# A change to a kernel

A Trainium2 kernel in raw Bass. Each change is traced through the code before it is run; then its result is given, and at the end why.

## The inputs

From the reference program:

~~~python
D_MODEL = 1024
BATCH = 1
SEQ = 512
DEPTH = 2
DA_HEADS = 4
DA_QK_DIM = 64
DA_V_DIM = 2 * DA_QK_DIM
DA_QK_WIDTH = DA_HEADS * 2 * DA_QK_DIM
DA_WIDTH = DA_HEADS * DA_V_DIM
ROPE_THETA = 500000.0
ROT_DIM = DA_QK_DIM // 4
Q_BLOCK = 128
HG_HEADS = 4
HG_K_DIM = 128
HG_V_DIM = 128
HG_K_WIDTH = HG_HEADS * HG_K_DIM
HG_V_WIDTH = HG_HEADS * HG_V_DIM
HG_CHUNK = 64
FFN_HIDDEN = -(-8 * D_MODEL // (3 * 256)) * 256
NORM_EPS = 1e-6
IN_SIZES = (DA_QK_WIDTH, DA_QK_WIDTH, DA_WIDTH,
            HG_K_WIDTH, HG_K_WIDTH, HG_K_WIDTH, HG_V_WIDTH, HG_V_WIDTH,
            D_MODEL, D_MODEL)
IN_WIDTH = sum(IN_SIZES)
D_MIX = D_MODEL
HEAD_DIM = 64
D_SC = D_MIX // 4
D_ATT = D_MIX // 2
D_CC = D_MIX // 4
N_Q_HEADS = D_ATT // HEAD_DIM
N_KV_HEADS = 2
GQA_GROUP = N_Q_HEADS // N_KV_HEADS
SC_WIDTH = 3
CC_WIDTH = 31
WINDOW = 128
BLOCK = 128
ROPE_THETA_2 = 10000.0
D_FF = 2816
LN_EPS = 1e-5
ALPHA = (2.0 * DEPTH) ** 0.25
BETA = (8.0 * DEPTH) ** -0.25
def setup_inputs(seed=0):
    out = dict(first_inputs(seed))
    for name, value in second_inputs(seed + 1).items():
        if name != "x":
            out[name + "_2"] = value
    return out
def setup_inputs(seed=0):
    import zlib
    import numpy as np
    out = dict(_drawn_inputs(seed))
    spreads = {}
    factors = {'da_norm': 4.342,
     'hg_norm': 6.102,
     'ffn_norm': 2.739,
     'attn_sink_2': 8.0,
     'cc_conv_b_2': 8.0,
     'cc_ln_g_2': 8.0,
     'cc_ln_b_2': 8.0}
    for name, (base, spread) in spreads.items():
        noise = np.random.default_rng([zlib.crc32(name.encode()), seed]).standard_normal(out[name].shape)
        drawn = base * np.exp(spread * noise) if base else spread * noise
        out[name] = __import__('jax').numpy.asarray(drawn.astype(out[name].dtype))
    for name, factor in factors.items():
        out[name] = (out[name] * factor).astype(out[name].dtype)
    return out
~~~

## The kernel

This version passes the check below. Parts that the changes do not touch are left out, as marked.

~~~python
import itertools
import math
from contextlib import ExitStack
import numpy as np
import concourse.bass as bass
from concourse import mybir
F32 = mybir.dt.float32
F32R = mybir.dt.float32r
U8 = mybir.dt.uint8
I32 = mybir.dt.int32
ALU = mybir.AluOpType
ACT = mybir.ActivationFunctionType
AXX = mybir.AxisListType.X
P = 128
D_MODEL = 1024
SEQ = 512
DEPTH = 2
KT = D_MODEL // P
# ... lines 19 to 25 left out
QB = SEQ // P
# ... lines 27 to 54 left out
        gate, head = LAST_GATES[c]
        return T_GATES[gate] + head
    if c < N_HEAD:
        return T_HEAD[c] + h + 1
    return T_GATES[c - N_HEAD] + h
# ... lines 60 to 65 stand in the diff
SIGMOID_CHUNKS = (1, 3)
PAIRS = 16
MIXED = ((2, 4), (3, 5), (10, 11), (12, 13), (14, 15), (6, 7), (8, 9), (0, 1))
MIX_ORDER = (2, 3, 4, 0, 1, 6, 7, 5)
FILLS2 = ((5, 0, 0), (2, 1, 1)) + ((2, 1, 2), (2, 1, 1)) * 7
# ... lines 71 to 84 left out
C2_SINK = C2_CLB + 2
NP2 = C2_SINK + 8
def row(t, i):
    if isinstance(i, int):
        return t[:, i, :]
    return t[:, bass.ds(i, 1), :].rearrange("p a b -> p (a b)")
# ... lines 91 to 100 left out
def build(nc, a_parked, a_x, a_wts, a_par1, a_par2, a_pos, a_c1, a_m1, a_c2, a_out):
    ctx = ExitStack()
    with ctx:
        offset = [(nc.sbuf_base + 31) // 32 * 32]
        def place(name, shape, dt=F32, at=None):
            size = int(np.prod(shape[1:])) * (1 if dt == U8 else 4)
            o = offset[0] if at is None else at
            if at is None:
                offset[0] = o + (size + 31) // 32 * 32
            return nc.alloc_sbuf_tensor_at(name, shape, dt, offset=o)
# ... lines 111 to 113 left out
        h_hi = place("h_hi", [P, KT, SEQ], F32R)
        h_lo = place("h_lo", [P, KT, SEQ], F32R)
# ... lines 116 to 119 left out
        M = place("M", [P, 48, SEQ])
# ... lines 121 to 131 left out
        par2 = place("par2", [P, 2, NP2])
        epsc = place("epsc", [P, 5])
        small = place("small", [P, 72])
        gb = place("gain_and_bias", [P, 2, 3, 32], F32R)
        k_base = offset[0]
        swap1 = place("swap1", [P, P])
        scanm = place("scanm", [P, SEQ])
        lvm = place("lvm", [P, len(LEVELS), P], U8)
        cos1 = place("cos1", [P, SEQ])
# ... lines 141 to 147 stand in the diff
        offset[0] = max(offset[0], k_end1)
        t_base = offset[0]
        n_t = (nc.sbuf_usable_end - t_base) // (2 * KB)
        def tmp(name, i, n=1):
            at = m_base + (N_T + i) * 2 * KB if i < 16 else t_base + (i - 16) * 2 * KB
            assert i + n <= 16 or (i >= 16 and i - 16 + n <= n_t), (name, n_t)
            return place(name, [P, n * SEQ], at=at)
# ... lines 155 to 180 left out
        def tmp2(name, shape):
            t = place(name, shape, at=off2[0])
            off2[0] += (int(np.prod(shape[1:])) * 4 + 31) // 32 * 32
            assert off2[0] <= m_base + 48 * 2 * KB
            return t
        PAD = CC_TAPS // 2
        up = tmp2("cc_padded", [P, 2, SEQ + 2 * PAD])
# ... lines 188 to 195 stand in the diff
        scored = [[tmp2(f"window_scores{j}{i}", [P, 3 * P + 1]) for i in range(2)] for j in range(2)]
        pe2 = [[tmp2(f"window_exps{j}{i}", [P, 3 * P + 1]) for i in range(2)] for j in range(2)]
        pT2 = [[tmp2(f"window_pT{j}{i}", [P, 3 * P]) for i in range(2)] for j in range(2)]
        cc = tmp2("cc_out", [P, 2, SEQ])
# ... lines 200 to 205 left out
        ps = [ctx.enter_context(nc.psum_tensor(f"ps{i}", [P, SEQ], F32)) for i in range(3)]
# ... lines 207 to 223 left out
        def sem(name):
            return ctx.enter_context(nc.semaphore(name))
# ... lines 226 to 236 left out
        s_const2 = sem("const2_loaded")
# ... lines 238 to 240 left out
        s_wlo = sem("w_lo_ready")
        s_used = sem("chunk_used")
        s_bank = sem("bank_taken")
# ... lines 244 to 336 left out
        s_flo = sem("centred_lo_ready")
        s_fold = sem("centred_tile_used")
        s_fst = sem("gain_and_bias_sums_ready")
        s_fg = sem("centred_gate_scaled")
# ... lines 341 to 350 stand in the diff
        q_p = sem("window_exp_ready")
        q_rc = sem("window_sum_inverted")
        q_w = sem("window_weights_ready")
        q_tp = sem("window_weights_transposed")
# ... lines 355 to 364 left out
        q_mlo = sem("mixed_lo_ready")
# ... lines 366 to 392 left out
        def held(t, qb):
            f0, f1 = frame(qb)
            return t[:, 3 * P - (f1 - f0):3 * P]
        @block.sync
        def _(eng):
# ... lines 398 to 410 left out
            for s in range(2):
                eng.wait_ge(s_wlo, 2 + s + 1)
# ... lines 413 to 415 left out
            eng.dma_start(par2[:], a_par2).then_inc(s_const, 16)
            with eng.Fori(2, DEPTH * (CH1 + CH2) // 2 + 1) as pair:
                for s in range(2):
                    src = a_wts[bass.ds(eng.snap(pair * 2 + s), 1)].rearrange("a p n -> p (a n)")
                    eng.wait_ge(s_wlo, pair * 2 + s + 1)
# ... lines 421 to 426 left out
        def _(eng):
# ... lines 428 to 430 left out
            def split_hi(pair, s):
                eng.wait_ge(s_raw[s], (pair + 1) * 16)
                eng.wait_ge(s_used, pair * 2 + s + 1)
# ... lines 434 to 440 left out
            def h_hi_of(version, i, k, gain):
                eng.wait_ge(s_xr, 8 * version + i + 1)
                act(h_hi[:, k, :], x[:, k, :], ACT.Copy, scale=gain(k)).then_inc(s_hhi, 1)
# ... lines 444 to 462 left out
            def gate_up(pair0, f, scaled, folded=None):
                def turn(j, splits=((1, 0), (1, 1)), later=((1, 0), (1, 1)), folded=None):
                    for t in range(2):
# ... lines 466 to 475 left out
                        else:
                            eng.wait_ge(s_used, pair * 2 + 3)
                            act(stg[t][:], ps[2 * t][:], ACT.Silu).then_inc(s_silu, 1)
                        eng.wait_ge(s_hidf, n + 1)
                        act(row(hid_hi, j * 2 + t), stg[t][:], ACT.Copy).then_inc(s_hidh, 1)
# ... lines 481 to 488 left out
            def first_high(k):
                eng.wait_ge(s_x[k], 16)
                act(h_hi[:, k, :], x[:, k, :], ACT.Copy, scale=par(par1, 0, C_AN + k)).then_inc(s_hhi, 1)
            eng.preload_act_table_set("natural_log_exp_and_others")
            for L in range(DEPTH):
                p_proj, p_ab, p_wo, p_gu, p_down = layer1(L)
                if L == 0:
# ... lines 496 to 502 left out
                    eng.wait_ge(s_used, 1)
# ... lines 504 to 550 left out
                def late_high(h):
                    hh = L * HEADS + h
                    eng.wait_ge(g_ot, hh + 1)
                    act(row(ob_hi, h), ob[:], ACT.Copy).then_inc(g_ohi, 1)
# ... lines 555 to 572 left out
                for h in range(HEADS):
# ... lines 574 to 584 left out
                    def scale_first(qb):
                        t = 2 * qb
                        eng.wait_ge(s_rr, hh * 4 + qb + 1)
                        act(pr[t % 4][:], pr[t % 4][:], ACT.Copy, scale=small[:, 48 + t:49 + t]).then_inc(s_ps, 1)
                    def weights_out(qb):
                        eng.wait_ge(s_wTp, hh * 4 + qb + 1)
                        if hh and qb == 0:
                            eng.wait_ge(g_olo, hh)
                        act(cube(wT[:], SEQ)[:, :, qb * P:(qb + 1) * P], cube(ps[2][:]), ACT.Copy).then_inc(s_wT, 1)
# ... lines 594 to 659 left out
                    act(row(oa_hi, h), stg[0][:], ACT.Copy).then_inc(s_ohi, 1)
# ... lines 661 to 673 left out
                def merge(j, end):
                    for s in range(2):
# ... lines 676 to 681 left out
                        act(row(mg_hi, j * 2 + s), stg[s][:], ACT.Copy).then_inc(s_hhi, 1)
                eng.wait_ge(s_bank, L * N_PROJ + N_PROJ + 2)
# ... lines 684 to 688 left out
                next_stage(2 * L + 1, p_wo * 2, IN_ORDER, lambda k: par(par1, L, C_FN + k))
                statistics(2 * L + 1, p_gu)
                gate_up(p_gu, L, True)
                split_pairs(p_down, DOWN_ROWS // 2)
# ... lines 693 to 702 stand in the diff
                def centred(q):
                    k = order[CENTRED[q]]
                    square(s_xc, n * KT + q + 1, q, k)
                    if to_matmul:
                        act(h_hi[:, k, :], x[:, k, :], ACT.Copy, scale=par(par2, L, C2_G[i] + k)).then_inc(s_fhi, 1)
# ... lines 708 to 721 left out
                for j in range(KT + 1):
                    if j < KT:
                        k = order[j]
                        eng.wait_ge(s_xn, n * KT + j + 1)
                        act(x[:, k, :], x[:, k, :], ACT.Identity, scale=par(par2, L, C2_G[i] + k),
                            bias=par(par2, L, C2_B[i] + k)).then_inc(s_xr, 1)
                    if j and to_matmul:
# ... lines 729 to 731 left out
                        else:
                            eng.wait_ge(s_used, c0 + KT + 4)
                        eng.wait_ge(s_xr, 8 * (V2 + n) + j)
                        act(h_hi[:, k, :], x[:, k, :], ACT.Copy).then_inc(s_hhi, 1)
# ... lines 736 to 740 left out
            for L in range(DEPTH):
                act(gb[:, L, :, 0:16], cube(par2[:, L, 0:48], 16), ACT.Copy).then_inc(s_gh, 1)
            for L in range(DEPTH):
# ... lines 744 to 749 left out
                in0, bank0, P0 = p_in * 2, BANK2 + L * N_IN2, L * PAIRS
                def take(n):
                    if n == 1:
                        eng.wait_ge(s_fu, 3 * L + 1)
                        act(row(M, T2_CG), row(M, T2_CG), ACT.Sigmoid, bias=folded_sums[:, 3:4]).then_inc(s_bank, 1)
                        return
                    func = ACT.Sigmoid if n in SIGMOID_CHUNKS else ACT.Copy
                    eng.wait_ge(s_used, in0 + n + 3)
                    act(row(M, IN_TILES[n]), ps[n if n < 4 else n % 2][:], func).then_inc(s_bank, 1)
                def exps(p):
                    j, qb = p % 2, p % QB
                    eng.wait_ge(q_nm, P0 + p + 1)
                    eng.wait_ge(q_sk, L * QB + p // QB + 1)
                    if p >= 2:
                        eng.wait_ge(q_tp, P0 + p - 1)
                    f0, f1 = frame(qb)
# ... lines 766 to 775 left out
                def copy_out(p):
                    j = p % 2
                    f0, f1 = frame(p % QB)
# ... lines 779 to 794 left out
                for p in range(PAIRS + 1):
# ... lines 796 to 802 left out
                    if p == 0:
                        eng.wait_ge(q_vTp, L + 1)
                        act(vt2[:], ps[7][:], ACT.Copy).then_inc(q_vT, 1)
# ... lines 806 to 841 left out
        def _(eng):
# ... lines 843 to 851 left out
            for L in range(DEPTH):
                add_all_squares(2 * L)
                def cosines(h):
                    hh = L * HEADS + h
                    eng.wait_ge(s_bank, projected(L, h, T_K))
# ... lines 857 to 859 left out
                    eng.tensor_tensor(kr[:], row(M, T_K + h), cos1[:], ALU.mult).then_inc(s_rc, 1)
                eng.wait_ge(s_sin, 2)
                cosines(0)
                for h in range(HEADS):
                    hh = L * HEADS + h
                    KK, BE = KKs[h % 2], BEs[h % 2]
                    eng.wait_ge(s_bank, projected(L, h, T_BG))
                    eng.tensor_scalar(row(M, T_BG + h), row(M, T_BG + h), GATE_FLOOR, None, ALU.max).then_inc(g_bc, 1)
# ... lines 868 to 895 left out
            def layer_norm(i, L, order):
                n = 3 * L + i
                eng.wait_ge(s_xp, n * N_PLAIN + N_CENTRE)
                eng.tensor_tensor(sq[0][:], x[:, order[0], :], x[:, order[1], :], ALU.add).then_inc(s_xs, 1)
# ... lines 900 to 915 left out
            for L in range(DEPTH):
                layer_norm(0, L, DOWN_ORDER)
                for t in range(QB):
                    if t or L:
                        eng.wait_ge(q_p, 2 * (L * PAIRS + t * QB))
# ... lines 921 to 928 left out
        def _(eng):
# ... lines 930 to 933 left out
            def split_lo(pair, s):
                eng.wait_ge(s_whi, pair * 2 + s + 1)
                tt(w_lo[:, s].rearrange("p a b -> p (a b)"), raw[:, s, :],
                   w_hi[:, s].rearrange("p a b -> p (a b)").bitcast(F32), ALU.subtract).then_inc(s_wlo, 1)
# ... lines 938 to 943 left out
            def next_stage(c0, order, bank, hv, gain):
                for i, k in enumerate(order):
                    eng.wait_ge(s_used, c0 + i + 3)
                    tt(x[:, k, :], x[:, k, :], bank(k)[:], ALU.add).then_inc(s_xr, 1)
# ... lines 948 to 953 left out
            def gate_up(pair0, f, n_rstd=None, folded=False):
                scaled = n_rstd is not None
                def turn(j, t, splits=((1, 0), (1, 1)), folded=False):
# ... lines 957 to 960 left out
                    eng.wait_ge(s_used, pair * 2 + 4)
# ... lines 962 to 1023 left out
            def angles():
                c1 = 6.28125
                c2 = 2029 / 2 ** 20
# ... lines 1027 to 1037 left out
            for L in range(DEPTH):
# ... lines 1039 to 1105 left out
                def rotate(h):
                    hh = L * HEADS + h
                    eng.wait_ge(s_sw, hh + 1)
                    for i in range(2):
                        tt(rt[i][:], ps[(2, 5)[i]][:], sin1[:], ALU.mult)
                    eng.drain()
                    eng.wait_ge(s_rc, hh + 1)
                    for i, dst in enumerate((qr, kr)):
                        last = tt(dst[:], dst[:], rt[i][:], ALU.add)
                    last.then_inc(s_qk, 1)
# ... lines 1116 to 1183 left out
                for h in range(HEADS):
# ... lines 1185 to 1198 left out
                    def weights(qb):
# ... lines 1200 to 1202 left out
                        stt(w[:], pr[(t + 1) % 4][:], small[:, 49 + t:50 + t], w[:], ALU.mult, ALU.add).then_inc(s_w, 1)
                    def take_fill(c):
                        n = fill_chunk(h, c)
                        eng.wait_ge(s_used, p_proj * 2 + n + 3)
# ... lines 1207 to 1215 left out
                    def keep(i):
                        eng.drain()
                        eng.wait_ge(g_lev, hh * 8 + i + 2)
                        mask = lvm[:, i, :].unsqueeze(1).broadcast_to([P, QB, P])
                        eng.copy_predicated(cube(sT[:]), mask, cube(ps[6 - i % 2][:])).then_inc(g_cp, 1)
                    def level(i):
# ... lines 1222 to 1225 left out
                        tt(blocks(Xb[i % 2], m), blocks(M, m, T_BQ + h), query_side(DEs[i % 2], m), ALU.mult).then_inc(g_X, 1)
# ... lines 1227 to 1236 left out
                    eng.wait_ge(s_bank, projected(L, h, T_BQ))
# ... lines 1238 to 1263 left out
                    tt(cube(DE[:]), tots.unsqueeze(2).broadcast_to([P, 2 * QB, P]), cube(BE[:]), ALU.subtract).then_inc(g_di, 1)
# ... lines 1265 to 1280 left out
                    tt(DE[:, SEQ:], row(M, T_BQ + h), DE[:, SEQ:], ALU.mult).then_inc(g_xi, 1)
# ... lines 1282 to 1313 left out
                    tt(row(oa_lo, h), stg[0][:], row(oa_hi, h).bitcast(F32), ALU.subtract).then_inc(s_olo, 1)
# ... lines 1315 to 1321 left out
                with eng.Fori(0, N_AB // 2) as j:
                    for s in range(2):
                        n = j * 2 + s
                        eng.wait_ge(s_used, (p_ab + j) * 2 + s + 3)
                        eng.wait_ge(s_msig, L * KT + n + 1)
                        tt(stg[s][:], ps[2 * s][:], row(M, j + T_GATES[s]), ALU.mult)
                        tt(stg[2 + s][:], ps[2 * s + 1][:], row(M, j + T_GATES[2 + s]), ALU.mult).then_inc(s_ab, 1)
                        split_lo(p_ab + j + 1, s)
                        eng.drain()
                        tt(stg[s][:], stg[s][:], stg[2 + s][:], ALU.add).then_inc(s_m, 1)
                        eng.wait_ge(s_hhi, (3 * L + 1) * KT + n + 1)
                        tt(row(mg_lo, n), stg[s][:], row(mg_hi, n).bitcast(F32), ALU.subtract).then_inc(s_hlo, 1)
# ... lines 1334 to 1338 left out
            def layer_norm(i, L, c0, order, evacuate, hv, folded_to=()):
# ... lines 1340 to 1353 left out
                def take_folded():
# ... lines 1355 to 1358 left out
                    eng.wait_ge(s_used, c0 + KT + 4)
# ... lines 1360 to 1364 left out
                for j, k in enumerate(order):
# ... lines 1366 to 1369 left out
                    eng.wait_ge(s_used, c0 + j + 3)
# ... lines 1371 to 1419 left out
            for L in range(DEPTH):
                eng.wait_ge(s_gh, L + 1)
                tt(gb[:, L, :, 16:32], cube(par2[:, L, 0:48], 16), gb[:, L, :, 0:16].bitcast(F32), ALU.subtract).then_inc(s_gl, 1)
            for L in range(DEPTH):
                p_gu1, p_down1, p_in, p_out, p_gu2, p_down2 = layer2(L)
                feed_forward(0, L, p_gu1, p_down1, 7 + 3 * L, 2 + 2 * L, None if L else 5, to_mixer)
                in0, bank0, P0 = p_in * 2, BANK2 + L * N_IN2, L * PAIRS
# ... lines 1427 to 1442 left out
                def gated(i):
                    eng.wait_ge(s_bank, bank0 + 2 * i + 4)
# ... lines 1445 to 1450 left out
                def short_input(i):
                    eng.wait_ge(s_bank, bank0 + IN_TILES.index(T2_SH + i) + 3)
# ... lines 1453 to 1455 left out
                def short_tap(i, t):
                    eng.drain()
                    stt(ysc[:, i, :], usc[:, i, t:t + SEQ], par(par2, L, i * SC_TAPS + C2_SW + t), ysc[:, i, :],
                        ALU.mult, ALU.add)
                def short_output(i):
                    eng.drain()
                    eng.wait_ge(s_bank, bank0 + IN_TILES.index(T2_SB + i) + 3)
                    tt(ysc[:, i, :], ysc[:, i, :], row(M, T2_SB + i), ALU.mult).then_inc(q_y, 1)
                def mixed_lo(k, src):
# ... lines 1465 to 1482 stand in the diff
                    eng.wait_ge(q_sc, P0 + p + 1)
                    for i in range(2):
                        eng.tensor_tensor_reduce(held(scored[j][i], p % QB), sc[:, i, f0:f1], band[:, f0:f1], DA_SCALE,
                                                 -3.0e38, ALU.add, ALU.max, high2[j][:, i:i + 1])
# ... lines 1487 to 1496 left out
                ts(sinks2, par2[:, L, C2_SINK:C2_SINK + 8], -1.0, None, ALU.mult)
                gated(0)
                convolve(2)
                split_chunk(in0 + 5)
                gated(1)
# ... lines 1502 to 1513 stand in the diff
                        for n in chunks_done_before(p):
                            split_chunk(in0 + n + 2)
                    if p < PAIRS:
                        masked_max(p)
# ... lines 1518 to 1530 left out
                    if p == PAIRS - 1:
                        eng.wait_ge(q_ccm, L + 1)
                        for i in range(2):
                            stt(cc[:, i, :], ps[6][:], -1.0 / 256, cc[:, i, :], ALU.mult, ALU.add).then_inc(q_ccx, 1)
# ... lines 1535 to 1564 left out
        def _(eng):
            mm = eng.matmul
            def three(out, s, b, hi, lo, start, stop):
                mm(out, w_hi[:, s, b, :], hi, start=start, stop=False, skip_group_check=True)
                mm(out, w_hi[:, s, b, :], lo, start=False, stop=False, skip_group_check=True)
                return mm(out, w_lo[:, s, b, :], hi, start=False, stop=stop, skip_group_check=True)
# ... lines 1571 to 1574 left out
            def first_pair(pair0, banks, split0, order, bank_free, sums, sums_after=0):
                for s in range(2):
# ... lines 1577 to 1579 left out
                    else:
                        eng.wait_ge(s_wlo, pair0 * 2 + s + 3)
                    bank_free(s)
                    for i, k in enumerate(order):
                        if halves and i == CHUNK // 2:
                            eng.wait_ge(s_wlo, pair0 * 2 + s + 3)
# ... lines 1586 to 1590 left out
                    last.then_inc(s_used, 1)
                    if s == sums_after:
                        sums()
            def paced(c, banks, split0, order, lag):
                for i in range(KT + lag):
                    for d, j in ((0, i), (1, i - lag)):
# ... lines 1597 to 1599 left out
                        if j == 0:
                            eng.wait_ge(s_wlo, c + d + 3)
# ... lines 1602 to 1605 left out
                        if j == KT - 1:
                            last.then_inc(s_used, 1)
            def stats(n):
# ... lines 1609 to 1611 left out
                mm(ps[7][:], ones[:], squared[KT - 1][:], start=False, stop=True).then_inc(s_squ, 1)
            def gate_up(pair0, f, first, folded=False):
                def turn(j, t):
                    pair = pair0 + j * 2 + t
                    eng.wait_ge(s_pair, f * FT + j * 2 + t + 1)
                    for s in range(2):
                        eng.wait_ge(s_wlo, pair * 2 + s + 3)
                        chunk(ps[2 * t + s][:], s).then_inc(s_used, 1)
# ... lines 1620 to 1626 left out
            def down(pair0, f, centre=None):
                eng.wait_ge(s_pair, FT * (f + 1) + 1)
                def turn(j, first):
                    for s in range(2):
                        eng.wait_ge(s_wlo, (pair0 + j) * 2 + s + 3)
                        hi, lo = row(hid_hi, j * 2 + s), row(hid_lo, j * 2 + s)
# ... lines 1633 to 1636 left out
                        last.then_inc(s_used, 1)
# ... lines 1638 to 1642 left out
                for i, n in enumerate(DOWN_ORDER):
                    s = i % 2
                    eng.wait_ge(s_wlo, pair0 * 2 + DOWN_ROWS + i + 3)
# ... lines 1646 to 1650 left out
                    last.then_inc(s_used, 1)
# ... lines 1652 to 1658 left out
            for L in range(DEPTH):
# ... lines 1660 to 1669 left out
                mm(ps[6][:, 0:2], ones[:], small[:, 34:36], start=True, stop=True).then_inc(s_lamp, 1)
                for s in range(2):
                    eng.wait_ge(s_wlo, (p_proj + 1) * 2 + s + 3)
                    chunk(ps[2 + s][:], s).then_inc(s_used, 1)
                def swap(h):
                    hh = L * HEADS + h
                    eng.wait_ge(s_bank, projected(L, h, T_K))
# ... lines 1677 to 1680 left out
                    mm(ps[5][:], swap1[:], row(M, T_K + h), start=True, stop=True).then_inc(s_sw, 1)
                def late_sum(h):
                    hh = L * HEADS + h
                    eng.wait_ge(g_osq, hh + 1)
                    mm(ps[6][:], ones[:], ob[:], start=True, stop=True).then_inc(g_ost, 1)
                if L == 0:
                    eng.wait_ge(s_ident, 32)
                for n in range(4, N_HEAD):
                    s = n % 2
                    eng.wait_ge(s_wlo, p_proj * 2 + n + 3)
                    eng.wait_ge(s_bank, L * N_PROJ + n + 1)
                    chunk(ps[s][:], s).then_inc(s_used, 1)
                    if n == 5:
                        swap(0)
                for h in range(HEADS):
# ... lines 1696 to 1698 left out
                    def fill(steps):
                        for _ in range(steps):
# ... lines 1701 to 1703 left out
                            if k == 0:
                                eng.wait_ge(s_wlo, p_proj * 2 + n + 3)
                                eng.wait_ge(s_bank, L * N_PROJ + n + 1)
                            last = three(ps[s][:], s, k, h_hi[:, k, :], h_lo[:, k, :], k == 0, k == KT - 1)
                            if k == KT - 1:
                                last.then_inc(s_used, 1)
                    def scores(qb):
                        if qb:
                            eng.wait_ge(s_p, hh * 8 + 2 * qb)
                        for i in range(2):
                            lo = 64 * i
# ... lines 1715 to 1717 left out
                    def turn_weights(qb):
                        eng.wait_ge(s_w, hh * 4 + qb + 1)
                        if qb >= 1:
                            eng.wait_ge(s_wT, hh * 4 + qb)
                        transpose4(ps[2][:], pr[2 * qb % 4][:]).then_inc(s_wTp, 1)
# ... lines 1723 to 1739 left out
                    eng.wait_ge(s_bank, projected(L, h, T_BQ))
# ... lines 1741 to 1748 left out
                    transpose4(ps[2][:], row(M, T_V + h)).then_inc(s_vTp, 1)
# ... lines 1750 to 1757 left out
                    eng.wait_ge(s_bank, projected(L, h, T_BG))
                    transpose4(ps[7][:], row(M, T_BI + h)).then_inc(g_vTp, 1)
# ... lines 1760 to 1806 left out
                    mm(sc[:, 1, :], ones[:], osq[:], start=True, stop=True).then_inc(s_ost, 1)
# ... lines 1808 to 1827 left out
                for s in range(2):
                    eng.wait_ge(s_wlo, p_ab * 2 + s + 3)
                    eng.wait_ge(s_ab, L * N_AB + s + 1)
                    eng.wait_ge(s_bank, L * N_PROJ + N_PROJ + 1)
# ... lines 1832 to 1835 left out
                for s in range(2):
                    chunk(ps[2 * s + 1][:], s, n=4, b0=4, hi=ob_hi, lo=ob_lo).then_inc(s_used, 1)
                with eng.Fori(1, N_AB // 2) as j:
                    for s in range(2):
                        eng.wait_ge(s_wlo, (p_ab + j) * 2 + s + 3)
                        eng.wait_ge(s_ab, L * N_AB + j * 2 + s + 1)
                        chunk(ps[2 * s][:], s, n=4, b0=0, hi=oa_hi, lo=oa_lo)
                        chunk(ps[2 * s + 1][:], s, n=4, b0=4, hi=ob_hi, lo=ob_lo).then_inc(s_used, 1)
                merged0 = 8 * (3 * L + 1)
                for n in range(N_WO):
                    s = n % 2
                    eng.wait_ge(s_wlo, p_wo * 2 + n + 3)
# ... lines 1848 to 1855 left out
                    last.then_inc(s_used, 1)
# ... lines 1857 to 1861 left out
            def centre_sum(n):
                eng.wait_ge(s_xs, n + 1)
                mm(ps[4][:], ones[:], sq[0][:], start=True, stop=True).then_inc(s_cs, 1)
            def sums(n, last_tile):
# ... lines 1866 to 1868 left out
                mm(ps[5][:], ones[:], x[:, last_tile, :], start=False, stop=True).then_inc(s_mu, 1)
                stats(5 + n)
            def gain_sums(i, L, c, s, lo, hi):
                if lo == 0:
                    eng.wait_ge(s_wlo, c + s + 3)
# ... lines 1874 to 1881 left out
            def folded_pair(i, L, c, order, bank_free):
                n = 3 * L + i
                def step(s, q, j):
# ... lines 1885 to 1888 left out
                    if q == KT - 1:
                        last.then_inc(s_used, 1)
# ... lines 1891 to 1905 left out
            for L in range(DEPTH):
# ... lines 1907 to 1921 left out
                in0, bank0, P0 = p_in * 2, BANK2 + L * N_IN2, L * PAIRS
                eng.wait_ge(s_bank, bank0 + 2)
                after_down(0, L, in0)
                paced(in0 + 2, ps[2:4], h1 + 8, DOWN_ORDER, 4)
                def in_chunk(n):
                    eng.wait_ge(s_wlo, in0 + n + 3)
# ... lines 1928 to 1955 stand in the diff
                        c, k = divmod(next(filled), KT)
                        n = N_FIRST + c
                        s = n % 2
                        if k == 0:
                            eng.wait_ge(s_wlo, in0 + n + 3)
                            eng.wait_ge(s_bank, bank0 + n + 1)
                        last = three(ps[s][:], s, k, h_hi[:, k, :], h_lo[:, k, :], k == 0, k == KT - 1)
                        if k == KT - 1:
                            last.then_inc(s_used, 1)
# ... lines 1965 to 1978 stand in the diff
                    eng.wait_ge(q_w, P0 + p + 1)
                    if p:
                        eng.wait_ge(q_pT, P0 + p)
                    for i in range(2):
                        src = held(pe2[p % 2][i], p % QB)
                        for f in range(f0, f1, P):
                            last = eng.transpose(ps[(5, 2)[i]][:, f:f + P], src[:, f - f0:f - f0 + P], ident[:])
                    last.then_inc(q_tp, 1)
                def product2(p):
# ... lines 1988 to 1999 stand in the diff
                def out_steps(s, lo, hi):
                    for j in range(lo, hi):
                        k = MIX_ORDER[j]
                        eng.wait_ge(q_mlo, L * KT + j + 1)
                        last = three(ps[s][:], s, k, mixed[:, MIXED[k][0], :], mixed[:, MIXED[k][1], :], j == 0, j == KT - 1)
                        if j == KT - 1:
                            last.then_inc(s_used, 1)
                fill(2)
                scores2(0)
                eng.wait_ge(s_bank, bank0 + IN_TILES.index(T2_V) + 3)
                transpose4(ps[7][:], row(M, T2_V)).then_inc(q_vTp, 1)
                fill(FILLS2[0][0] - 2)
                for p in range(PAIRS):
# ... lines 2013 to 2016 left out
                    if p:
                        turn2(p - 1)
                    fill(b)
                    if p == 2:
# ... lines 2021 to 2028 stand in the diff
                        eng.wait_ge(q_mlo, L * KT + 3)
                        for i in range(2):
                            last = mm(ps[6][:], ones[:], cc[:, i, :], start=(i == 0), stop=(i == 1))
                        last.then_inc(q_ccm, 1)
                assert next(filled) == (N_IN2 - N_FIRST) * KT
                for s in range(2):
                    eng.wait_ge(s_wlo, p_out * 2 + s + 3)
                    eng.wait_ge(s_bank, bank0 + N_IN2 + 1 + s)
# ... lines 2037 to 2051 left out
                for n in range(2, N_OUT2):
                    s = n % 2
                    eng.wait_ge(s_wlo, p_out * 2 + n + 3)
# ... lines 2055 to 2057 left out
                    else:
                        eng.wait_ge(s_xc, (3 * L + 1) * KT + CENTRED.index(j) + 1)
# ... lines 2060 to 2067 left out
def constants():
# ... lines 2069 to 2079 left out
    inv = (np.float32(ROPE_THETA) ** (-(np.arange(0, 16, 2, dtype=np.float32) / np.float32(16)))).astype(np.float32)
    invf = np.where(d < 16, inv[d % half], 0.0).astype(np.float32)
    cols = np.stack([np.full(P, EPS), np.full(P, LN_EPS), invf, np.ones(P), np.full(P, LN_EPS / ALPHA ** 2)], 1).astype(np.float32)
    scan = np.ones((P, SEQ), np.float32)
    scan[:, ::P] = 0.0
    c1 = np.concatenate([ident, ones, swap, cols, scan], 1)
    m1 = np.zeros((P, len(LEVELS), P), np.float32)
# ... lines 2087 to 2108 stand in the diff
    return w.reshape(k // P, P, n // P, P).transpose(2, 1, 0, 3)
def feed_forward(w_gu, w_down):
    gu = by_output(w_gu).reshape(2, FT, P, CHUNK, P).transpose(1, 0, 2, 3, 4)
    rows = w_down.reshape(FT, P, KT, P)
    last = rows[DOWN_ROWS:].transpose(2, 1, 0, 3)[list(DOWN_ORDER)]
    return [gu.reshape(N_GU, P, CHUNK, P), rows[:DOWN_ROWS], last]
def tiles(v):
    return v.reshape(-1, P).T
def kernel(**inputs):
# ... lines 2118 to 2120 left out
    stream = []
    for l in range(DEPTH):
        w_in = by_output(a["w_in"][l])
        gates = w_in[N_T:].reshape(2, HEADS, 2, P, CHUNK, P).transpose(0, 2, 1, 3, 4, 5).reshape(4, HEADS, P, CHUNK, P)
        tile_of = {T_GATES[c] + h + N_T: gates[c, h] for c in range(4) for h in range(HEADS)}
        stream.append(w_in[[t for t in T_HEAD]])
        stream.append(np.stack([w_in[t] if t < N_T else tile_of[t] for t in fill_tiles()]))
        stream.append(np.concatenate([by_output(a["w_a"][l]), by_output(a["w_b"][l])], 2))
        stream.append(by_output(a["w_o"][l]))
# ... lines 2130 to 2137 stand in the diff
    par1 = np.zeros((P, 2, NP1), np.float32)
    for l in range(DEPTH):
        par1[:, l, C_AN:C_AN + 8] = tiles(a["attn_norm"][l])
        par1[:, l, C_FN:C_FN + 8] = tiles(a["ffn_norm"][l])
        par1[:, l, C_DN:C_DN + 4] = tiles(a["da_norm"][l])
# ... lines 2143 to 2150 left out
    par2 = np.zeros((P, 2, NP2), np.float32)
    for l in range(DEPTH):
        for i in range(3):
            par2[:, l, C2_G[i]:C2_G[i] + 8] = tiles(a[f"ln{i + 1}_g_2"][l])
            par2[:, l, C2_B[i]:C2_B[i] + 8] = tiles(a[f"ln{i + 1}_b_2"][l])
        sw, cw = a["sc_conv_w_2"][l], a["cc_conv_w_2"][l]
        par2[:, l, C2_SW:C2_SW + 6] = sw.reshape(SC_TAPS, 2, P).transpose(2, 1, 0).reshape(P, -1)
        par2[:, l, C2_CW:C2_CW + 62] = cw.reshape(CC_TAPS, 2, P).transpose(2, 1, 0).reshape(P, -1)
# ... lines 2159 to 2165 stand in the diff
        "wts": np.ascontiguousarray(wts), "par1": par1, "par2": par2, "pos": a["positions"][0],
        "c1": c1, "m1": m1, "c2": c2,
    }
    nc = bacc.Bacc("TRN2", target_bir_lowering=False, num_devices=1)
    args = [nc.dram_tensor(k, v.shape, mybir.dt.from_np(v.dtype), kind="ExternalInput").ap() for k, v in arrays.items()]
# ... lines 2171 to 2175 left out
~~~

## The check

Each version is built for the chip and then run in the instruction-level simulator with its race detector on. The run must end, and the outputs must be finite and agree with the reference within bounds. A version can fail by a data race, a semaphore race, a deadlock, NaN or inf, wrong values, a read of memory that it has not written, or a refusal by the build. The simulator fills memory that was never written with NaN and refuses most reads of bytes that still belong to an earlier tile.

## Change 1, to the kernel above

~~~diff
--- before.py
+++ after.py
@@ -60,6 +60,9 @@
 def fill_tiles():
     return [fill_row(h, c) + (N_T if is_gate(h, c) else 0) for h in range(HEADS) for c in range(N_FILL)]
 T2_SB, T2_SC, T2_SH, T2_Q, T2_K, T2_V, T2_CA, T2_CG = 0, 2, 4, 6, 10, 11, 12, 14
+HEAD_DIMS = [*range(0, 16), *range(32, 48), *range(16, 32), *range(48, 64)]
+HEAD_PAIRS = [h for t in range(4) for h in (t, t + 4)]
+PARTNER2 = [m + 16 if m < 16 else m - 16 for m in range(32)]
 CC_TAPS = 31
 IN_TILES = (12, 14, 13, 15, 6, 10, 11, 7, 8, 2, 4, 9, 3, 5, 0, 1)
 N_FIRST = 7
@@ -141,7 +144,6 @@
         sin1 = place("sin1", [P, SEQ])
         k_end1 = offset[0]
         offset[0] = k_base
-        moves2 = place("moves2", [P, 5, P])
         band = place("band", [P, 3 * P])
         cos2 = place("cos2", [P, SEQ])
         sin2 = place("sin2", [P, SEQ])
@@ -188,8 +190,8 @@
         mixed = place("mixed", [P, 16, SEQ], F32R, at=m_base)
         usc = tmp2("sc_padded", [P, 2, SEQ + 2])
         ysc = tmp2("y_sc", [P, 2, SEQ])
-        kk2 = tmp2("k_rotated", [P, 2, SEQ])
-        ktmp = tmp2("k_rotation", [P, 2, SEQ])
+        kk2 = tmp2("k_rotated", [P, SEQ])
+        ktmp = tmp2("k_rotation", [P, SEQ])
         vt2 = tmp2("v_by_token", [P, SEQ])
         q2 = [tmp2(f"q_rotated{i}", [P, SEQ]) for i in range(2)]
         qtmp = tmp2("q_rotation", [P, SEQ])
@@ -341,10 +343,8 @@
         s_fu = sem("centred_up_scaled")
         q_sk = sem("sink_columns_written")
         q_y = sem("sc_output_ready")
-        q_ksw = sem("k_copies_ready")
         q_vTp = sem("v2_transposed")
         q_vT = sem("v2_T_ready")
-        q_qsw = sem("q_partner_ready")
         q_q = sem("q_rotated_ready")
         q_sc = sem("window_scores_ready")
         q_nm = sem("window_max_ready")
@@ -693,10 +693,9 @@
                 g0, c0 = (C_FIN, 0) if L == DEPTH - 1 else (C_AN, L + 1)
                 next_stage(2 * L + 2, p_down * 2 + DOWN_ROWS, DOWN_ORDER, lambda k: par(par1, c0, g0 + k),
                            L < DEPTH - 1)
-            eng.dma_start(moves2[:], a_c2[:, 0:5 * P].rearrange("p (a b) -> p a b", b=P)).then_inc(s_const2, 16)
-            eng.dma_start(band[:], a_c2[:, 5 * P:8 * P]).then_inc(s_const2, 16)
-            eng.dma_start(cos2[:], a_c2[:, 8 * P:8 * P + SEQ]).then_inc(s_const2, 16)
-            eng.dma_start(sin2[:], a_c2[:, 8 * P + SEQ:8 * P + 2 * SEQ]).then_inc(s_const2, 16)
+            eng.dma_start(band[:], a_c2[:, 0:3 * P]).then_inc(s_const2, 16)
+            eng.dma_start(cos2[:], a_c2[:, 3 * P:3 * P + SEQ]).then_inc(s_const2, 16)
+            eng.dma_start(sin2[:], a_c2[:, 3 * P + SEQ:3 * P + 2 * SEQ]).then_inc(s_const2, 16)
             def layer_norm(i, L, c0, order):
                 n = 3 * L + i
                 to_matmul = n < 3 * DEPTH - 1
@@ -1465,18 +1464,18 @@
                     eng.wait_ge(q_mhi, L * KT + MIX_ORDER.index(k) + 1)
                     tt(mixed[:, MIXED[k][1], :], src, mixed[:, MIXED[k][0], :].bitcast(F32),
                        ALU.subtract).then_inc(q_mlo, 1)
-                def rotate_k(g):
-                    eng.wait_ge(q_ksw, L * 2 + g + 1)
-                    tt(kk2[:, g, :], ps[(2, 3)[g]][:], cos2[:], ALU.mult)
-                    tt(ktmp[:, g, :], ps[(5, 4)[g]][:], sin2[:], ALU.mult)
-                    eng.drain()
-                    tt(kk2[:, g, :], kk2[:, g, :], ktmp[:, g, :], ALU.add).then_inc(q_q, 1)
+                def rotate(dst, part, tile):
+                    eng.wait_ge(s_bank, bank0 + IN_TILES.index(tile) + 3)
+                    eng.stream_shuffle(part[:], row(M, tile), PARTNER2)
+                    tt(dst[:], row(M, tile), cos2[:], ALU.mult)
+                    eng.drain()
+                    tt(part[:], part[:], sin2[:], ALU.mult)
+                    eng.drain()
+                    tt(dst[:], dst[:], part[:], ALU.add).then_inc(q_q, 1)
+                def rotate_k():
+                    rotate(kk2, ktmp, T2_K)
                 def rotate_q(t):
-                    eng.wait_ge(q_qsw, L * QB + t + 1)
-                    tt(q2[t % 2][:], row(M, T2_Q + t), cos2[:], ALU.mult)
-                    tt(qtmp[:], ps[6 + t % 2][:], sin2[:], ALU.mult)
-                    eng.drain()
-                    tt(q2[t % 2][:], q2[t % 2][:], qtmp[:], ALU.add).then_inc(q_q, 1)
+                    rotate(q2[t % 2], qtmp, T2_Q + t)
                 def masked_max(p):
                     j, t = p % 2, p // QB
                     f0, f1 = frame(p % QB)
@@ -1502,12 +1501,11 @@
                 convolve(4)
                 split_chunk(in0 + 6)
                 convolve(5)
-                eng.wait_ge(s_const2, 64)
+                eng.wait_ge(s_const2, 48)
                 rotate_q(0)
                 split_chunk(in0 + 7)
                 convolve(2)
-                rotate_k(0)
-                rotate_k(1)
+                rotate_k()
                 split_chunk(in0 + 8)
                 for p in range(PAIRS + 1):
                     if p == PAIRS - 1:
@@ -1928,28 +1926,8 @@
                     if n >= 4:
                         eng.wait_ge(s_bank, bank0 + n - 1)
                     chunk(ps[n if n < 4 else n % 2][:], n % 2).then_inc(s_used, 1)
-                def partner_of_q(t):
-                    eng.wait_ge(s_bank, bank0 + IN_TILES.index(T2_Q + t) + 3)
-                    if t >= 2:
-                        eng.wait_ge(q_mlo, L * KT + t - 1)
-                    mm(ps[6 + t % 2][:], moves2[:, 0, :], row(M, T2_Q + t), start=True, stop=True).then_inc(q_qsw, 1)
-                def copies_of_k():
-                    eng.wait_ge(s_bank, bank0 + IN_TILES.index(T2_K) + 3)
-                    for g in range(2):
-                        mm(ps[(2, 3)[g]][:], moves2[:, 1 + g, :], M[:, T2_K, :], start=True, stop=True)
-                        mm(ps[(5, 4)[g]][:], moves2[:, 3 + g, :], M[:, T2_K, :], start=True, stop=True).then_inc(q_ksw, 1)
-                for n in range(4, N_FIRST - 1):
+                for n in range(4, N_FIRST):
                     in_chunk(n)
-                eng.wait_ge(s_const2, 64)
-                partner_of_q(0)
-                n = N_FIRST - 1
-                eng.wait_ge(s_wlo, in0 + n + 3)
-                eng.wait_ge(s_bank, bank0 + n + 1)
-                for k in range(KT):
-                    if k == 2:
-                        copies_of_k()
-                    last = three(ps[n % 2][:], n % 2, k, h_hi[:, k, :], h_lo[:, k, :], k == 0, k == KT - 1)
-                last.then_inc(s_used, 1)
                 filled = itertools.count()
                 def fill(steps):
                     for _ in range(steps):
@@ -1965,14 +1943,14 @@
                 def scores2(p):
                     t, qb = p // QB, p % QB
                     f0, f1 = frame(qb)
-                    eng.wait_ge(q_q, L * 6 + 3 + t)
+                    eng.wait_ge(q_q, L * 5 + 2 + t)
                     if p:
                         eng.wait_ge(q_nm, P0 + p)
                     k0 = (qb - 1) * P + f0
                     for i in range(2):
                         lo = 64 * i
                         last = mm(sc[:, i, f0:f1], q2[t % 2][lo:lo + 64, qb * P:(qb + 1) * P],
-                                  kk2[lo:lo + 64, t // 2, k0:k0 + f1 - f0], start=True, stop=True)
+                                  kk2[lo:lo + 64, k0:k0 + f1 - f0], start=True, stop=True)
                     last.then_inc(q_sc, 1)
                 def turn2(p):
                     f0, f1 = frame(p % QB)
@@ -1988,12 +1966,14 @@
                     t, qb = p // QB, p % QB
                     f0, f1 = frame(qb)
                     eng.wait_ge(q_pT, P0 + p + 1)
+                    if qb == 0 and t >= 2:
+                        eng.wait_ge(q_mlo, L * KT + t - 1)
                     for f in range(f0, f1, P):
                         kb = qb - 1 + f // P
                         for i in range(2):
                             lo = 64 * i
                             last = mm(ps[6 + t % 2][lo:lo + 64, qb * P:(qb + 1) * P],
-                                      vt2[:, kb * P + 64 * (t // 2):kb * P + 64 * (t // 2) + 64], pT2[p % 2][i][:, f:f + P],
+                                      vt2[:, kb * P + lo:kb * P + lo + 64], pT2[p % 2][i][:, f:f + P],
                                       start=(qb == 0 and f == f0), stop=(qb == QB - 1 and f == f1 - P),
                                       skip_group_check=True)
                     last.then_inc(q_pv, 1)
@@ -2021,8 +2001,6 @@
                         eng.wait_ge(q_vT, L + 1)
                     if p >= 2:
                         product2(p - 2)
-                    if p in (2, 6, 10):
-                        partner_of_q(p // 4 + 1)
                     fill(c)
                     if p == PAIRS - 2:
                         eng.wait_ge(q_ccb, 2 * L + 2)
@@ -2087,22 +2065,14 @@
     s, t = p[:, None], p[None, :]
     for i, m in enumerate(LEVELS):
         m1[:, i] = (s // (2 * m) == t // (2 * m)) & (s // m != t // m)
-    swap2 = np.zeros((P, P), np.float32)
-    for m in range(P):
-        if d[m] < 32:
-            swap2[m + 32, m] = -1.0
-        else:
-            swap2[m - 32, m] = 1.0
-    dup = np.zeros((2, P, P), np.float32)
-    for g in range(2):
-        dup[g, g * 64 + d, p] = 1.0
-    moves = [swap2, dup[0], dup[1], dup[0] @ swap2, dup[1] @ swap2]
     j = np.arange(3 * P)[None, :]
     outside = (j < s) | (j > s + 2 * P)
     mask = np.where(outside, np.float32(-8e30), np.float32(0))
     inv2 = (np.float32(ROPE_THETA_2) ** (-np.arange(32, dtype=np.float32) / np.float32(32))).astype(np.float32)
-    ang = np.arange(SEQ, dtype=np.float32)[None, :] * inv2[d % 32][:, None]
-    c2 = np.concatenate([*moves, mask, np.cos(ang), np.sin(ang)], 1).astype(np.float32)
+    dim = np.array(HEAD_DIMS)[d]
+    ang = np.arange(SEQ, dtype=np.float32)[None, :] * inv2[dim % 32][:, None]
+    side = np.where(dim < 32, np.float32(-1), np.float32(1))[:, None]
+    c2 = np.concatenate([mask, np.cos(ang), side * np.sin(ang)], 1).astype(np.float32)
     return np.ascontiguousarray(c1), m1.reshape(P, -1), np.ascontiguousarray(c2)
 def by_output(w):
     k, n = w.shape
@@ -2130,8 +2100,13 @@
         stream += feed_forward(np.concatenate([a["w_gate"][l], a["w_up"][l]], 1), a["w_down"][l])
     for l in range(DEPTH):
         stream += feed_forward(a["ffn1_w_gu_2"][l], a["ffn1_w_down_2"][l])
-        stream.append(by_output(a["w_in_2"][l])[list(IN_TILES)])
-        stream.append(by_output(a["w_out_2"][l]))
+        w_in2, w_out2 = a["w_in_2"][l].copy(), a["w_out_2"][l].copy()
+        q0, k0 = T2_Q * P, T2_K * P
+        w_in2[:, q0:k0] = w_in2[:, q0:k0].reshape(-1, 8, 64)[:, HEAD_PAIRS][:, :, HEAD_DIMS].reshape(-1, 512)
+        w_in2[:, k0:k0 + P] = w_in2[:, k0:k0 + P].reshape(-1, 2, 64)[:, :, HEAD_DIMS].reshape(-1, P)
+        w_out2[2 * P:6 * P] = w_out2[2 * P:6 * P].reshape(8, 64, -1)[HEAD_PAIRS].reshape(512, -1)
+        stream.append(by_output(w_in2)[list(IN_TILES)])
+        stream.append(by_output(w_out2))
         stream += feed_forward(a["ffn2_w_gu_2"][l], a["ffn2_w_down_2"][l])
     stream.append(np.zeros((2, P, CHUNK, P), np.float32))
     wts = np.concatenate(stream, 0).reshape(-1, P, CHUNK * P)
@@ -2159,7 +2134,7 @@
         par2[:, l, C2_CB:C2_CB + 2] = tiles(a["cc_conv_b_2"][l])
         par2[:, l, C2_CG:C2_CG + 2] = tiles(a["cc_ln_g_2"][l])
         par2[:, l, C2_CLB:C2_CLB + 2] = tiles(a["cc_ln_b_2"][l])
-        par2[:, l, C2_SINK:C2_SINK + 8] = a["attn_sink_2"][l][None, :]
+        par2[:, l, C2_SINK:C2_SINK + 8] = a["attn_sink_2"][l][None, HEAD_PAIRS]
     c1, m1, c2 = constants()
     arrays = {
         "xT": np.ascontiguousarray(a["x"][0].T.reshape(KT, P, SEQ).transpose(1, 0, 2)),
~~~

### Trace

1. The diff, in order.
- New host lists: `HEAD_DIMS` (64 positions), `HEAD_PAIRS` = 0,4,1,5,2,6,3,7, `PARTNER2` (32 entries).
- `moves2` goes; `band`, `cos2`, `sin2` move down 2560 B.
- `kk2`, `ktmp` shrink to [P, SEQ]; later `tmp2` tensors move down.
- `q_ksw`, `q_qsw` go. Three constant DMAs remain.
- Vector: `rotate` with `stream_shuffle`; the `s_const2` wait becomes 48; one `rotate_k()`.
- PE: `partner_of_q` and `copies_of_k` go; chunk 6 now runs through `in_chunk`.
- `scores2` waits `L * 5 + 2 + t` and indexes a 2-D `kk2`; `product2` gains a `q_mlo` wait and takes V columns by `lo`.
- Host: tables, permuted `w_in_2`, `w_out_2`, sinks.

2. Does the shuffle find the rotation partner? Positions 0-15 hold dims 0-15, 16-31 hold 32-47, 32-47 hold 16-31, 48-63 hold 48-63. Position 3 reads position 19, dim 35; position 35 (dim 19) reads 51 (dim 51); position 19 reads 3. All stay inside 32 partitions, and the list is its own inverse, so its direction is immaterial. The old `swap2` gave minus for dims below 32 and plus above; `side` does the same, and `dim % 32` picks the frequency. The values agree.

3. Heads. Tile t now holds heads t and t+4 in its lower and upper halves. With a group of four, these use KV heads 0 and 1. `kk2[lo:lo + 64, ...]` gives KV head i, and `vt2[:, kb * P + lo:...+64]` gives V head i. Q columns 768 to 1279 get both permutations, K columns 1280 to 1407 only `HEAD_DIMS`, V none. `w_out2[256:768]` has its head blocks in `HEAD_PAIRS` order, matching output tiles 2 to 5. Sink column 2t+i receives head t+4i. The `[None, HEAD_PAIRS]` index gives (1, 8), which broadcasts into the eight columns. The sink column's use is left out.

4. Operands. The block uses `copy_predicated` and reads PSUM, so it is Vector. `stream_shuffle` reads an fp32 SBUF row of M and writes SBUF; the Trainium skill's VectorE page describes it as a 32-way permutation running at 1×. All binary operands start at partition 0. The exact builder signature is not shown.

5. Same-engine hazards in `rotate`: the shuffle writes `part`, the first `tt` writes `dst`, then a drain, then `part` is scaled in place, another drain, then the add reads both. Each dependent read has `eng.drain()` before it. M row readiness is `bank0 + index + 3`: Q0 +7, K +8, Q1 +10, Q2 +11, Q3 +14.

6. `q_q` counts. A layer has Q0, K, Q1, Q2, Q3, five increments. Scores for t=0 need 2, t=1 need 3, t=3 need 5; for L=1, 7 to 10. `L * 5 + 2 + t` fits.

7. Removed `q_qsw` also ordered the overwrite of `q2[0]` at t=2 after PE scores 0 to 3. What replaces it? `partner_of_q(2)` ran at PE p=6, so the passing order places `rotate_q(2)` no earlier than the vector work PE then required. By then `masked_max` has waited `q_sc` past P0+4, the last score reading `q2[0]` for t=0. The `rotate_q` call lines are left out, but the old PE waits pin them this far. For t=3, scores through p=7 are covered likewise.

8. Banks 6 and 7 in `product2`. t=0 and t=1 write later than the old partner matmuls did. Bank 7 first held V; `eng.wait_ge(q_vT, L + 1)` precedes its products. At p=8, bank 6 is reused after `q_mlo` L*8+1, the split of tile 2 (first in `MIX_ORDER`). At p=12, bank 7 waits for +2, tile 3. The old code needed these counts at PE turns 6 and 10; now they are needed at 10 and 14, so no new cycle appears. Convolution sums still wait for +3.

9. Banks 2 to 5. `copies_of_k` waited for bank0+8. Scores 0 now inherit that through `rotate_k` and `q_q`, so takes 2 and 3 are complete.

10. Chunk 6. It formerly waited `bank0 + n + 1` = bank0+7; `in_chunk` waits `bank0 + n - 1` = bank0+5. It writes `ps[0]`, last filled by chunk 4 and read by take(4), whose count is bank0+7. Chunks 4 and 5 replace chunks 0 and 1, for which n-1 suffices; for 6 the direct wait is two counts short. Does anything else order it?

11. The weight path may. Chunk 6 waits `s_wlo` in0+9. Vector's `split_chunk(in0 + 6)` follows Scalar's high half, and that half needs chunk 4 used. Scalar also performs take(4), and the Trainium skill's PSUM page calls the ScalarE queue strict FIFO. If Scalar takes chunk n and then splits in0+n+2, take(4) precedes the high half, the low half and chunk 6. If it splits first, PE may write bank 0 during the take. Those Scalar calls are left out. The vector pattern "for n in chunks_done_before(p): split_chunk(in0 + n + 2)", and the AB loop's reading banks before `split_lo`, favour take first, but that is inference.

12. Progress at the same place: Vector has issued splits 5 and 6 before `rotate_q(0)` waits for take(4), and chunk 5 is available before `rotate_k` waits for take(5). PE needs only split 6 for chunk 6. The chain advances.

13. Constants: DMA widths are 384 + 512 + 512, matching `c2`; three increments of 16 reach 48 before cosine use, and band reads follow on Vector. The new destination range lies within the old one, after the same waits. `mixed` overwrites M row 10 only after scores have used `q_q`, hence after K's reads; rows 8 and 9 follow later in `MIX_ORDER`. The shrunken `tmp2` tensors save 4096 B, so space is not at risk; their exact overlaps are left out.

14. Weighing: arithmetic, head mapping and counts close. The riskiest new access is chunk 6's write to `ps[0]` under the weaker bank wait, possibly a data race. Its likely closure is `eng.wait_ge(s_wlo, in0 + n + 3)` through Scalar's queue. The forecast leans to a pass, with bank 0 as the chief reservation.

Verdict before the run: it passes the check (chance of passing: 66 in 100).

### Result

The version failed with a data race.

~~~text
PsumBankConflict: PSUM bank conflict (core 0): PE WRITE(ps0) and the earlier Activation READ(ps0) both use PSUM bank 0, partitions 0-31, and nothing orders them: the earlier instruction is Activation instruction #1027 and engine PE is only synchronized with Activation instructions through #1026.
Prior Instruction I-2269 : ACT Activation wait:S[chunk_used]>=333 out=[dt.float32@M_55_set+3072:[[24576, 128], [1, 512]]] in=[dt.float32@ps0_set:[[512, 128], [1, 512]], 0, 1, 0] func=ActivationFunctionType.Copy  update:S[bank_taken]++1
Current Instruction I-14990 :  PE Matmult wait:S[bank_taken]>=101 out=[dt.float32@ps0_set:[[512, 128], [1, 512]]] in=[dt.float32r@h_hi_50_set:[[4096, 128], [1, 512]], dt.float32r@w_hi_53_set:[[2048, 128], [1, 128]]] start_tensor_calc=True stop_tensor_calc=False tile_size=(128, 128) tile_position=(0, 0) 
~~~

## Trying a fix

Steps 10 and 11 found it. Activation #1027, waiting `chunk_used` 333, writes M offset 3072, tile 6: take(4). Taking the PE instruction as chunk 6, `bank_taken` 101 is bank0+5. The weight path likely stops at #1026. Chunk 6 needs bank0+7; `fill` already has it.

~~~diff
--- before.py
+++ after.py
@@ -1925,5 +1925,5 @@
                     eng.wait_ge(s_wlo, in0 + n + 3)
                     if n >= 4:
-                        eng.wait_ge(s_bank, bank0 + n - 1)
+                        eng.wait_ge(s_bank, bank0 + (n - 1 if n < 6 else n + 1))
                     chunk(ps[n if n < 4 else n % 2][:], n % 2).then_inc(s_used, 1)
                 for n in range(4, N_FIRST):
~~~

Chunks 4 and 5 keep their waits; chunk 6 waits bank0+7, reached only when take(4) has finished reading `ps[0]`. That take needs chunk 4, which PE issued earlier, and the original kernel made the same wait before chunk 6, so a deadlock is unlikely. The remaining risk is a fault that the race hid: the left-out `rotate_q` call order, the shuffle's direction or a later bank reuse. The traced mapping and counts favour a pass. Chance of passing: 83 in 100.

The patched version passed the check.

The run passed, so `bank0 + n + 1` for chunk 6 orders its writes after take(4); the patched version was not run on a chip. The patch cures the fault and keeps the whole change. It gives up only the overlap of chunk 6's first matmuls with that take, which was the race itself. The remark on where the weight path stops rests on left-out Scalar lines. No other printed place needs mending. The shuffle's direction, named above as a remaining risk, was none: `PARTNER2` is its own inverse, as step 2 says.

## Why change 1 failed

A PSUM bank may be written again, in the quadrants that another engine reads, only after that read has finished. In this kernel `s_bank` counts those reads, at index + 3 for a take, and `s_wlo` says that weights are ready. Before the change, chunk 6 had its own wait, `bank0 + n + 1`, which protected bank 0.

A run on a chip could go wrong too. By the Trainium skill's PSUM page, a TensorE write and a ScalarE read in one bank and quadrant at the same time raise `PSUM_COLLISION`, and the reader mostly gets wrong data. Chunk 6 could also overwrite results not yet taken.

The trace in hindsight. Step 11 went wrong. Step 10 had the fault: "for 6 the direct wait is two counts short". Step 11 then let "favour take first, but that is inference" outweigh it, and step 14 called the `s_wlo` wait the likely closure, which it was not, and forecast a pass. The assumption was that Scalar takes chunk 4 before it splits the weights for chunk 6. The message fits the other order.

The vector lines cited do not bear on Scalar's order: `split_chunk(in0 + n + 2)` in the pair loop says nothing about where Scalar places its takes.

The printed code gave better evidence. The removed block had both `eng.wait_ge(s_wlo, in0 + n + 3)` and `eng.wait_ge(s_bank, bank0 + n + 1)`, and `fill` has the same pair for later chunks that alternate banks 0 and 1. No printed line made the bank wait redundant. The counts in steps 5, 6 and 10 hold on recount.

To carry over. When a specially written loop trip is folded into a general helper, compare its removed waits with the helper's for that index, and find which take last read the PSUM bank. A weight-ready semaphore covers that take only if the code orders the take before the split behind it; where those lines are left out, it cannot be counted on.
